# A change to a kernel

A Trainium2 kernel in Tile. Each change is traced through the code before it is run; then its result is given, and at the end why.

## The inputs

From the reference program:

~~~python
D_MODEL = 1024
BATCH = 1
SEQ = 512
DEPTH = 2
ATTN_HEADS = 16
ATTN_KV_HEADS = 4
ATTN_GROUP = ATTN_HEADS // ATTN_KV_HEADS
ATTN_HEAD_DIM = 64
ATTN_Q_DIM = ATTN_HEADS * ATTN_HEAD_DIM
ATTN_KV_DIM = ATTN_KV_HEADS * ATTN_HEAD_DIM
ATTN_IN_DIM = ATTN_Q_DIM + 2 * ATTN_KV_DIM
WINDOW = 128
ATTN_BLOCK = 128
ROPE_DIM = ATTN_HEAD_DIM // 4
ROPE_THETA = 500000.0
GDN_QK_HEADS = 8
GDN_V_HEADS = 16
GDN_HEAD_K = 128
GDN_HEAD_V = 128
GDN_CONV = 4
GDN_CHUNK = 64
GDN_KEY_DIM = GDN_QK_HEADS * GDN_HEAD_K
GDN_VAL_DIM = GDN_V_HEADS * GDN_HEAD_V
GDN_QKV_DIM = 2 * GDN_KEY_DIM + GDN_VAL_DIM
GDN_IN_DIM = GDN_QKV_DIM + GDN_VAL_DIM + 2 * GDN_V_HEADS
D_FF = 3 * D_MODEL
FFN_CONV = 3
N_ATTN_LAYERS = (DEPTH + 1) // 2
N_GDN_LAYERS = DEPTH // 2
EPS = 1e-6
kernel_name = "hybrid_swa_sink_gdn_convffn"
~~~

The reference program's inputs, by name, type and shape:

~~~text
x: float32 [1, 512, 1024]
positions: int32 [1, 512]
mixer_norm: float32 [2, 1024]
ffn_norm: float32 [2, 1024]
attn_w_in: float32 [1, 1024, 1536]
attn_q_gain: float32 [1, 64]
attn_k_gain: float32 [1, 64]
attn_sinks: float32 [1, 16]
attn_w_out: float32 [1, 1024, 1024]
gdn_w_in: float32 [1, 1024, 6176]
gdn_conv: float32 [1, 4, 4096]
gdn_a_log: float32 [1, 16]
gdn_dt_bias: float32 [1, 16]
gdn_norm: float32 [1, 128]
gdn_w_out: float32 [1, 2048, 1024]
ffn_w_up: float32 [2, 1024, 6144]
ffn_conv: float32 [2, 3, 3072]
ffn_conv_b: float32 [2, 3072]
ffn_w_down: float32 [2, 3072, 1024]
~~~

## The kernel

This version passes the check below. Parts that the changes do not touch are left out, as marked.

~~~python
import heapq
from contextlib import ExitStack
import numpy as np
import concourse.bass as bass
import concourse.tile as tile
from concourse import bacc, mybir
from concourse.bass_utils import run_bass_kernel_spmd
F32 = mybir.dt.float32
F32R = mybir.dt.float32r
I32 = mybir.dt.int32
AF = mybir.ActivationFunctionType
ALU = mybir.AluOpType
AX = mybir.AxisListType
P = 128
T = 512
NB = 4
D = 1024
KT = 8
EPS = 1e-6
def layout(x, positions, mixer_norm, ffn_norm, attn_w_in, attn_q_gain, attn_k_gain, attn_sinks,
           attn_w_out, gdn_w_in, gdn_conv, gdn_a_log, gdn_dt_bias, gdn_norm, gdn_w_out,
           ffn_w_up, ffn_conv, ffn_conv_b, ffn_w_down):
    c = np.ascontiguousarray
    a = {}
    a["xT"] = c(x[0].T.reshape(KT, P, T))
# ... lines 26 to 34 left out
    w = attn_w_in[0]
    w = np.concatenate([w[:, 1024:1280], w[:, :512], w[:, 1280:], w[:, 512:1024]], axis=1)
    a["win"] = c(w.reshape(2, 4, P, 6, 256).transpose(3, 0, 2, 1, 4)).reshape(6, 2, P, 1024)
    wo = attn_w_out[0].reshape(2, 2, 4, 64, D).transpose(0, 2, 1, 3, 4).reshape(KT, P, KT, P)
    a["wout"] = c(wo.reshape(2, 4, P, KT, P).transpose(0, 3, 2, 1, 4)).reshape(2, KT, P, 512)
    a["rows"] = c(np.concatenate([attn_q_gain[0], attn_k_gain[0], attn_sinks[0]]))
    a["pos"] = c(positions[0].reshape(NB, P).T)
    a["freq"] = (500000.0 ** (-np.arange(0, 16, 2, dtype=np.float64) / 16)).astype(np.float32)
    i, j = np.arange(P)[:, None], np.arange(2 * P)[None]
    a["band"] = np.where((i + P - j >= 0) & (i + P - j < P), 0.0, -1e30).astype(np.float32)
    a["cols"] = c(np.concatenate(cols, axis=1))
    w = gdn_w_in[0].reshape(KT, P, -1).transpose(1, 0, 2)
    a["gin"] = c(w[:, :, :6144].reshape(P, KT, 48, P).transpose(2, 0, 1, 3)).reshape(48, P, 1024)
    a["gba"] = c(w[:, :, 6144:]).reshape(P, KT * 32)
    a["gout"] = c(gdn_w_out[0].reshape(4, 4, P, 4, 2, P).transpose(0, 3, 2, 4, 1, 5)).reshape(4, 4, P, 1024)
    a["grow"] = c(np.concatenate([gdn_a_log[0], gdn_dt_bias[0]]))
    a["tri"] = c(np.triu(np.ones((P, P), np.float32)))
    a["low"] = np.where(np.arange(P)[None] < np.arange(P)[:, None], -1e30, 0.0).astype(np.float32)
    a["ident"] = np.eye(P, dtype=np.float32)
    r = np.arange(P)
    sel = [(r // 16 == n) for n in range(NB)] + [(r < 64) & (r % 16 == h) for h in range(16)]
    a["sel"] = c(np.stack(sel, axis=1).astype(np.float32))
    return a
C_MIX, C_FFN, C_FCONV, C_GCONV, C_GN, C_FB, C_END = 0, 16, 32, 176, 304, 305, 353
class Builder:
    def __init__(self, tc, ctx, ins, out):
        self.tc, self.nc, self.ins, self.out = tc, tc.nc, ins, out
        pool = lambda name, bufs, **kw: ctx.enter_context(tc.tile_pool(name=name, bufs=bufs, **kw))
        self.const = pool("const", 1)
        self.wp = pool("wp", 3)
        self.big = pool("big", 36)
        self.tmp = pool("tmp", 8)
        self.small = pool("small", 3)
        self.gx = pool("gx", 1)
        self.ps = pool("ps", 8, space=bass.MemoryType.PSUM)
        self.aux = tc.nc.sync
        self.queue, self.now, self.seq = [], 0, 0
        self.dram = pool("dram", 1, space=bass.MemoryType.DRAM)
        nc = self.nc
        self.cols = self.const.tile([P, C_END], F32, name="cols")
        self.ident = self.const.tile([P, P], F32, name="ident")
        self.ones = self.const.tile([P, 1], F32, name="ones")
        nc.vector.memset(self.ones, 1.0)
    def spawn(self, gen, delay=0):
        self.seq += 1
        heapq.heappush(self.queue, (self.now + delay, self.seq, gen))
    def pump(self, w=1):
        self.now += w
        while self.queue and self.queue[0][0] <= self.now:
            gen = heapq.heappop(self.queue)[2]
            try:
                self.spawn(gen, next(gen) or 1)
            except StopIteration:
                pass
    def until(self, done):
        while not done():
            assert self.queue
            self.pump()
    def drain(self):
        while self.queue:
            self.pump()
    def psum(self):
        return self.ps.tile([P, 512], F32, tag="ps", name="ps")
    def t2(self, dt=F32):
        return self.tmp.tile([P, T], dt, tag="t2", name="t2")
    def a2(self, dt=F32R):
        return self.big.tile([P, T], dt, tag="a2", name="a2")
    def col(self, i):
        return self.cols[:, i:i + 1]
    def weight(self, src, cols=1024, parts=1):
        nc = self.nc
        raw = self.wp.tile([P, 1024], F32, tag="raw", name="raw")
        hi = self.wp.tile([P, 1024], F32R, tag="whi", name="whi")
        lo = self.wp.tile([P, 1024], F32R, tag="wlo", name="wlo")
        w = cols // parts
        for i in range(parts):
            s = slice(i * w, (i + 1) * w)
            nc.sync.dma_start(raw[:, s], src[:, s])
            nc.scalar.copy(hi[:, s], raw[:, s])
            nc.vector.tensor_tensor(lo[:, s], raw[:, s], hi[:, s].bitcast(F32), op=ALU.subtract)
        return hi, lo
    def split(self, src, hi, lo):
        nc = self.nc
        nc.scalar.copy(hi, src)
        nc.vector.tensor_tensor(lo, src, hi.bitcast(F32), op=ALU.subtract)
    def mm3(self, ps, w, x, first, last):
        mm = self.nc.tensor.matmul
        mm(ps, w[0], x[0], start=first, stop=False)
        mm(ps, w[0], x[1], start=False, stop=False)
        mm(ps, w[1], x[0], start=False, stop=last)
    def dense(self, ps, hi, lo, x, n=KT, w=P, grain=2):
        for k in range(n):
            s = slice(k * w, (k + 1) * w)
            self.mm3(ps, (hi[:, s], lo[:, s]), x[k], k == 0, k == n - 1)
            if k % grain == grain - 1:
                self.pump(grain / 2)
    def rsqrt(self, y, x, n):
        nc = self.nc
        t = self.small.tile([P, 64], F32, tag="nt", name="nt")[:, :n]
        nc.vector.tensor_scalar(t.bitcast(I32), x.bitcast(I32), 1, None, op0=ALU.logical_shift_right)
        nc.vector.tensor_scalar(y.bitcast(I32), t.bitcast(I32), -1.0, float(0x5F3759DF), op0=ALU.mult, op1=ALU.add)
        nc.vector.tensor_scalar(x, x, -0.5, None, op0=ALU.mult)
        for _ in range(3):
            nc.vector.tensor_tensor(t, y, y, op=ALU.mult)
            nc.vector.tensor_tensor(t, t, x, op=ALU.mult)
            nc.vector.scalar_tensor_tensor(y, t, 1.5, y, op0=ALU.add, op1=ALU.mult)
    def norm_tile(self, h, m, gain):
        self.norm_square(h, m)
        self.norm_split(h, m, gain)
    def norm_square(self, h, m):
        nc = self.nc
        if m == 0:
            self.acc = self.t2()
            nc.scalar.activation(self.acc, h, AF.Square)
        else:
            sq = self.t2()
            nc.scalar.activation(sq, h, AF.Square)
            nc.vector.tensor_tensor(self.acc, self.acc, sq, op=ALU.add)
    def norm_split(self, h, m, gain):
        nc = self.nc
        if m == 0:
            self.u = []
        hi, lo = self.a2(), self.a2()
        g = self.col(gain + m)
        nc.scalar.activation(hi, h, AF.Copy, scale=g)
        nc.vector.scalar_tensor_tensor(lo, h, g, hi.bitcast(F32), op0=ALU.mult, op1=ALU.subtract)
        self.u.append((hi, lo))
    def norm_end(self, wait=2):
# ... lines 163 to 166 left out
        for t in range(NB):
            nc.tensor.matmul(ps[:, t:t + 1], acc[:, t * P:(t + 1) * P], self.ones, start=True, stop=True)
        v = self.small.tile([P, NB], F32, tag="rv", name="rv")
        nc.vector.tensor_scalar(v, ps[:, :NB], 1.0 / D, EPS, op0=ALU.mult, op1=ALU.add)
        r = self.small.tile([P, NB], F32, tag="rc", name="rc")
# ... lines 172 to 174 left out
        for t in range(NB):
            nc.tensor.matmul(pb[:, t * P:(t + 1) * P], r[:, t:t + 1].to_broadcast([P, P]), self.ident,
                             start=True, stop=True)
        bc = self.tmp.tile([P, T], F32, tag="rbc", name="rbc", bufs=1)
        nc.scalar.copy(bc, pb)
        self.rc, self.bc = r, bc
    def normalise(self, h, m, gain):
        nc = self.nc
        t = self.t2()
        nc.vector.tensor_tensor(t, h, self.bc, op=ALU.mult)
        hi, lo = self.a2(), self.a2()
        g = self.col(gain + m)
        nc.scalar.activation(hi, t, AF.Copy, scale=g)
        nc.vector.scalar_tensor_tensor(lo, t, g, hi.bitcast(F32), op0=ALU.mult, op1=ALU.subtract)
        self.u.append((hi, lo))
    def ffn(self, l, h, after):
        nc = self.nc
        u = self.u
        for third in range(3):
            act = []
            for j in range(third * 8, third * 8 + 8):
                gu = []
                for b in range(2):
                    hi, lo = self.weight(self.ins["up"][l, j, b])
                    ps = self.psum()
                    self.dense(ps, hi, lo, u)
# ... lines 201 to 204 left out
                nc.vector.tensor_tensor(g, gu[0], self.bc, op=ALU.mult)
                nc.scalar.activation(y, g, AF.Identity, bias=self.col(C_FB + l * 24 + j), scale=self.col(cw + 2))
                nc.vector.scalar_tensor_tensor(y[:, 1:], g[:, :T - 1], self.col(cw + 1), y[:, 1:], op0=ALU.mult, op1=ALU.add)
                nc.vector.scalar_tensor_tensor(y[:, 2:], g[:, :T - 2], self.col(cw), y[:, 2:], op0=ALU.mult, op1=ALU.add)
# ... lines 209 to 211 left out
                nc.vector.tensor_tensor(t, t, y, op=ALU.mult)
                hi, lo = self.a2(), self.a2()
                self.split(t, hi, lo)
                act.append((hi, lo))
# ... lines 216 to 222 left out
    def rope(self):
        nc = self.nc
        n = NB * 8
        V = nc.vector
        new = lambda: self.ax.tile([P, n], F32, tag="ra", name="ra", bufs=10)
        pos = self.ax.tile([P, NB], I32, name="pos", bufs=1)
        nc.sync.dma_start(pos, self.ins["pos"])
        fr = self.ax.tile([P, 8], F32, name="fr", bufs=1)
        nc.sync.dma_start(fr, self.ins["freq"].partition_broadcast(P))
        pf = self.ax.tile([P, NB], F32, name="pf", bufs=1)
# ... lines 233 to 240 left out
        c3 = float(np.float32(tp - c1 - c2))
        def nearest(x, scale):
            o = new()
            V.tensor_scalar(o, x, scale, magic, op0=ALU.mult, op1=ALU.add)
            V.tensor_scalar(o, o, -magic, None, op0=ALU.add)
            return o
        def wrap(r, k):
            for cc in (c1, c2, c3):
                V.scalar_tensor_tensor(r, k, -cc, r, op0=ALU.mult, op1=ALU.add)
# ... lines 250 to 264 left out
        A = nearest(ang, 1.0 / 4096)
        B = new()
# ... lines 267 to 273 left out
        V.tensor_tensor(B, B, r0, op=ALU.add)
        V.tensor_tensor(B, B, r1, op=ALU.add)
        wrap(B, nearest(B, 1.0 / tp))
        C = new()
# ... lines 278 to 280 left out
        self.cc = self.ax.tile([P, NB, 2, 8], F32, name="cc", bufs=1)
        self.sn = self.ax.tile([P, NB, 2, 8], F32, name="sn", bufs=1)
# ... lines 283 to 290 left out
    def attn_setup(self):
        nc = self.nc
        rows = self.ax.tile([P, 144], F32, name="rows", bufs=1)
        nc.sync.dma_start(rows, self.ins["rows"].partition_broadcast(P))
        self.rows = rows
        self.gcol = self.ax.tile([P, 2], F32, name="gcol", bufs=1)
# ... lines 297 to 301 left out
        self.band = self.ax.tile([P, 2 * P], F32, name="band", bufs=1)
        nc.sync.dma_start(self.band, self.ins["band"])
        self.rope()
    def qk_norm(self, pss, dst, gain):
        nc = self.nc
        V = nc.vector
        th = lambda t: t.rearrange("p (t h) -> p t h", h=4)
        ss = self.small.tile([P, 64], F32, tag="ss", name="ss")[:, :16]
        f = self.small.tile([P, 64], F32, tag="ss2", name="ss2")[:, :16]
        r2 = self.small.tile([P, NB], F32, tag="r2", name="r2")
        rt = self.rc.unsqueeze(2).broadcast_to([P, NB, 4])
        V.tensor_tensor(r2, self.rc, self.rc, op=ALU.mult)
# ... lines 314 to 322 left out
        V.tensor_tensor(th(ss), th(ss), r2.unsqueeze(2).broadcast_to([P, NB, 4]), op=ALU.mult)
        V.tensor_scalar(ss, ss, EPS, None, op0=ALU.add)
        self.rsqrt(f, ss, 16)
        V.tensor_tensor(th(f), th(f), rt, op=ALU.mult)
        g = self.rows[:, gain:gain + 16].unsqueeze(1).unsqueeze(1).broadcast_to([P, 2, 4, 16])
        for i in range(2):
# ... lines 329 to 335 left out
            tm = self.ax.tile([P, 2, 4, 16], F32, tag="rt", name="rt", bufs=2)
# ... lines 337 to 345 left out
    def attn(self, h, after):
# ... lines 347 to 350 left out
        self.ax = stack.enter_context(self.tc.tile_pool(name="ax", bufs=2))
        kT = [at.tile([P, T], F32, tag="a2", name="a2") for _ in range(4)]
        v = self.ax.tile([P, NB, 256], F32, tag="v", name="v", bufs=1)
        qT, ao, ready = {}, {}, set()
        def post(c, pss):
            while self.bc is None:
                yield 0.5
            if c == 3:
                for t in range(NB):
                    nc.scalar.activation(v[:, t], pss[t // 2][:, (t % 2) * 256:(t % 2) * 256 + 256], AF.Copy, scale=self.rc[:, t:t + 1])
                ready.add("v")
                return
            qn = self.ax.tile([P, 2, 8, 64], F32, tag="qn", name="qn", bufs=2)
            self.qk_norm(pss, qn, 64 if c == 0 else 0)
            qv = qn.rearrange("p i (t h) d -> p (i t) h d", h=4)
            if c == 0:
                kd = self.ax.tile([P, NB, 4, 2, 64], F32, tag="kd", name="kd", bufs=1)
                for i in range(2):
                    (nc.scalar.copy if i else nc.vector.tensor_copy)(kd[:, :, :, i], qv)
            yield 8 if c == 0 else 6
            dst = kT if c == 0 else [at.tile([P, T], F32, tag="a2", name="a2") for _ in range(2)]
            for i, x in enumerate(dst):
                pt = self.psum()
                for t in range(NB):
                    a = kd[:, t, i] if c == 0 else qv[:, t, 2 * i:2 * i + 2]
                    nc.tensor.transpose(pt[:, t * P:(t + 1) * P], a.rearrange("p h d -> p (h d)"), self.ident)
                nc.scalar.activation(x, pt, AF.Copy, scale=self.gcol[:, (c == 0):(c == 0) + 1])
                yield 1
            if c:
# ... lines 380 to 382 left out
        def lane(i):
            sc, pT = {}, {}
            for x in range(NB + 2):
                if x >= 2:
# ... lines 387 to 389 left out
                    if n == 0:
                        ao[i] = [(self.a2(), self.a2()) for _ in range(4)]
                    po = self.psum()
                    both = [pT.pop((n, j)) for j in range(2)]
                    for b in range(len(both[0])):
                        for j in range(2):
                            self.attn_values(n, 2 * i + j, both[j], v, po, b)
                    for g in range(4):
                        s = slice(n * P, (n + 1) * P)
# ... lines 399 to 414 left out
        def lanes():
            for i in range(2):
                yield from lane(i)
        for c in range(6):
            W = self.W0 if c == 0 else [self.weight(self.ins["win"][c, kp]) for kp in range(2)]
# ... lines 420 to 434 left out
        for i in range(2):
            self.until(lambda: ("o", i) in ready)
            for m in range(KT):
                hi, lo = self.weight(self.ins["wout"][i, m], 512)
                ps = self.psum()
                self.dense(ps, hi, lo, ao[i], 4, grain=1)
# ... lines 441 to 444 left out
    def attn_scores(self, n, kv, qT, kT):
        nc = self.nc
        W = P if n == 0 else 2 * P
        k0 = 0 if n == 0 else (n - 1) * P
        sc = self.ax.tile([P, 4, 2 * P], F32, tag="sc", name="sc", bufs=4)
        mx = self.small.tile([P, 4], F32, tag="mx", name="mx")
        nm = self.small.tile([P, 4], F32, tag="nm", name="nm")
        sm = self.small.tile([P, 4], F32, tag="sm", name="sm")
        es = self.small.tile([P, 4], F32, tag="es", name="es")
        sink = self.rows[:, 128 + kv * 4:128 + kv * 4 + 4]
        pss = [self.psum(), self.psum()]
        for g in range(4):
            r = slice((g % 2) * 64, (g % 2) * 64 + 64)
            nc.tensor.matmul(pss[g % 2][:, (g // 2) * W:(g // 2) * W + W], qT[g // 2][r, n * P:(n + 1) * P],
                             kT[r, k0:k0 + W], start=True, stop=True)
        for g in range(4):
            nc.vector.tensor_tensor_reduce(sc[:, g, :W], pss[g % 2][:, (g // 2) * W:(g // 2) * W + W],
                                           self.band[:, 2 * P - W:], 1.0, sink[:, g:g + 1], ALU.add, ALU.max, mx[:, g:g + 1])
        nc.vector.tensor_scalar(nm, mx, -1.0, None, op0=ALU.mult)
        nc.vector.tensor_tensor(es, sink, mx, op=ALU.subtract)
        nc.scalar.activation(es, es, AF.Exp)
        for g in range(4):
            nc.scalar.activation(sc[:, g, :W], sc[:, g, :W], AF.Exp, bias=nm[:, g:g + 1], accum_out=sm[:, g:g + 1])
        nc.vector.tensor_tensor(sm, sm, es, op=ALU.add)
        nc.vector.reciprocal(sm, sm)
        for g in range(4):
            (nc.gpsimd if g % 2 else nc.vector).tensor_scalar(sc[:, g, :W], sc[:, g, :W], sm[:, g:g + 1], None, op0=ALU.mult)
        return sc
    def attn_turn(self, n, sc):
        nc = self.nc
        out = []
        for b in range(1 if n == 0 else 2):
            pt = self.psum()
            for g in range(4):
                nc.tensor.transpose(pt[:, g * P:(g + 1) * P], sc[:, g, b * P:(b + 1) * P], self.ident)
            pT = self.ax.tile([P, T], F32, tag="pT", name="pT", bufs=6)
            nc.scalar.copy(pT, pt)
            out.append(pT)
        return out
    def attn_values(self, n, kv, pT, v, po, b):
        j, last = kv % 2, len(pT) - 1
        blk = n - last + b
        self.nc.tensor.matmul(po[j * 64:j * 64 + 64, :], v[:, blk, kv * 64:kv * 64 + 64], pT[b], start=b == 0, stop=b == last,
                              skip_group_check=True)
    def in_tile(self, j, u):
        hi, lo = self.weight(self.ins["gin"][j])
        ps = self.psum()
        self.dense(ps, hi, lo, u, grain=1)
        return ps
    def conv(self, j, ps, dst, raw=False):
        nc = self.nc
        g = ps
        if raw:
            g = self.t2()
            nc.vector.tensor_tensor(g, ps, self.bc, op=ALU.mult)
        cw = C_GCONV + j * 4
        nc.scalar.activation(dst, g, AF.Copy, scale=self.col(cw + 3))
        for i in range(1, 4):
            nc.vector.scalar_tensor_tensor(dst[:, i:], g[:, :T - i], self.col(cw + 3 - i), dst[:, i:], op0=ALU.mult, op1=ALU.add)
        nc.scalar.activation(dst, dst, AF.Silu)
    def turn(self, src):
        pt = self.psum()
        for n in range(NB):
            s = slice(n * P, (n + 1) * P)
            self.nc.tensor.transpose(pt[:, s], src[:, s], self.ident)
        return pt
    def hub(self, name, h=16):
        return self.gx.tile([P, NB, h], F32, name=name, bufs=1)
    def gates(self, u, ready):
        nc, gx = self.nc, self.gx
        V = nc.vector
        flat = lambda t: t.rearrange("p n h -> p (n h)")
        tri = gx.tile([P, P], F32, name="tri")
        low = gx.tile([P, P], F32, name="low")
        sel = gx.tile([P, 20], F32, name="sel")
        full = gx.tile([P, P], F32, name="full")
        grow = gx.tile([P, 32], F32, name="grow")
        self.aux.dma_start(tri, self.ins["tri"])
        self.aux.dma_start(low, self.ins["low"])
        self.aux.dma_start(sel, self.ins["sel"])
        self.aux.dma_start(grow, self.ins["grow"].partition_broadcast(P))
        V.memset(full, 1.0)
        self.lowr, self.identr = gx.tile([P, P], F32R, name="lowr"), gx.tile([P, P], F32R, name="identr")
        self.selr = gx.tile([P, 16], F32R, name="selr")
        nc.scalar.copy(self.lowr, low)
        nc.scalar.copy(self.identr, self.ident)
        nc.scalar.copy(self.selr, sel[:, 4:])
        hi, lo = self.weight(self.ins["gba"], 256)
        ps = self.psum()
        for k in range(KT):
            s = slice(k * 32, (k + 1) * 32)
            self.mm3(ps[:32], (hi[:, s], lo[:, s]), u[k], k == 0, k == KT - 1)
        ba = self.t2()
        V.tensor_tensor(ba[:32], ps[:32], self.bc[:32], op=ALU.mult)
        yield 2
        pt = self.psum()
        for t in range(NB):
            nc.tensor.transpose(pt[:, t * 32:(t + 1) * 32], ba[:32, t * P:(t + 1) * P], self.ident[:32, :32])
        pv = pt[:, :128].rearrange("p (n c) -> p n c", c=32)
        self.beta, x = self.hub("beta"), self.hub("gx")
        beta = self.beta
        V.tensor_scalar(beta, pv[:, :, 0:16], -1.0, 87.0, op0=ALU.mult, op1=ALU.min)
        V.tensor_tensor(x, pv[:, :, 16:32], grow[:, 16:32].unsqueeze(1).broadcast_to([P, NB, 16]), op=ALU.add)
        nc.scalar.activation(beta, beta, AF.Exp)
        V.tensor_scalar(beta, beta, 1.0, None, op0=ALU.add)
        V.reciprocal(beta, beta)
        ea = gx.tile([P, 16], F32, name="ea")
        nc.scalar.activation(ea, grow[:, 0:16], AF.Exp)
        e, q, s2 = self.hub("ge"), self.hub("gq"), self.hub("gs2")
        V.scalar_tensor_tensor(e, x, -1.0, x, op0=ALU.mult, op1=ALU.max)
        nc.scalar.activation(e, e, AF.Exp, scale=-1.0)
        V.tensor_scalar(q, e, 2.0, None, op0=ALU.add)
        V.reciprocal(q, q)
        V.tensor_tensor(e, e, q, op=ALU.mult)
        V.tensor_tensor(s2, e, e, op=ALU.mult)
        V.tensor_scalar(q, s2, 1.0 / 15, None, op0=ALU.mult)
        yield 2
        for d in (13, 11, 9, 7, 5, 3):
            V.scalar_tensor_tensor(q, q, 1.0 / d, s2, op0=ALU.add, op1=ALU.mult)
        V.scalar_tensor_tensor(q, q, 1.0, e, op0=ALU.add, op1=ALU.mult)
        V.tensor_scalar(x, x, 0.0, None, op0=ALU.max)
        V.scalar_tensor_tensor(x, q, 2.0, x, op0=ALU.mult, op1=ALU.add)
        V.scalar_tensor_tensor(x, x, -1.0, ea.unsqueeze(1).broadcast_to([P, NB, 16]), op0=ALU.mult, op1=ALU.mult)
        yield 2
        ps = self.psum()
        nc.tensor.matmul(ps[:, 0:64], tri, flat(x), start=True, stop=True)
        nc.tensor.matmul(ps[:, 64:128], full, flat(x), start=True, stop=True)
        both = gx.tile([P, 2, NB, 16], F32, name="both")
        self.gc, self.e1 = both[:, 0], both[:, 1]
        self.e2, self.egl = self.hub("e2"), self.hub("egl")
        pf = ps[:, :128].rearrange("p (i n h) -> p i n h", i=2, n=NB)
        V.tensor_copy(self.gc, pf[:, 0])
        V.tensor_tensor(self.e2, pf[:, 1], self.gc, op=ALU.subtract)
        nc.scalar.activation(self.e1, self.gc, AF.Exp)
        nc.scalar.activation(self.e2, self.e2, AF.Exp)
        nc.scalar.activation(self.egl, pf[:, 1], AF.Exp)
        yield 2
        pt = self.psum()
        nc.tensor.transpose(pt[:, 0:P], both.rearrange("p i n h -> p (i n h)"), self.ident)
        bt = gx.tile([P, P], F32, name="bt")
        V.tensor_copy(bt, pt[:, 0:P])
        self.rows2 = [self.a2().rearrange("p (n c) -> p n c", n=NB) for _ in range(2)]
        hi, lo = self.rows2
        for n in range(NB):
            nc.scalar.activation(hi[:, n], bt, AF.Copy, scale=sel[:, n:n + 1])
            V.scalar_tensor_tensor(lo[:, n], bt, sel[:, n:n + 1], hi[:, n].bitcast(F32), op0=ALU.mult, op1=ALU.subtract)
        self.ngc = self.hub("ngc")
        V.tensor_scalar(self.ngc, self.gc, -1.0, None, op0=ALU.mult)
        self.rowd = self.dram.tile([2, NB, 16, P], F32, name="rowd")
        self.aux.dma_start(self.rowd.rearrange("i n h c -> (i n h) c"), bt)
        ready.add("gates")
    def inv_norm(self, ss, name):
        r = self.hub(name, 8)
        self.nc.vector.tensor_scalar(ss, ss, EPS, None, op0=ALU.add)
        self.rsqrt(r.rearrange("p n h -> p (n h)"), ss.rearrange("p n h -> p (n h)"), 32)
        return r
    def gdn(self, h, hd, stack, after):
        nc, gx = self.nc, self.gx
        V = nc.vector
        dram = lambda nm, sh: self.dram.tile(sh, F32, name=nm)
        four = lambda t: t.rearrange("p (n c) -> p n c", n=NB)
        ready = set()
        u, self.u = self.u, []
        d = self.d = {nm: dram(nm + "d", [8, P, 2, NB, P]) for nm in ("v", "z", "D")}
        d["kt"] = dram("ktd", [8, P, T])
# ... lines 610 to 612 left out
        kT, qT = self.kT, self.qT = [], []
        ss = {"k": self.hub("ssk", 8), "q": self.hub("ssq", 8)}
        self.ssk, self.ssq = ss["k"], ss["q"]
        def post_qk(nm, j, ps):
            x = self.a2(F32)
            (kT if nm == "k" else qT).append(x)
            self.conv(j + (8 if nm == "k" else 0), ps, x, nm == "k")
            yield 7 if nm == "k" else 10
            pt = self.turn(x)
            if nm == "k":
                t = self.t2()
                nc.scalar.copy(t, pt)
                nc.scalar.dma_start(d["kt"][j], t)
            junk = self.t2()
# ... lines 627 to 630 left out
        def post_v(hh, ps):
            x = self.t2()
            self.conv(16 + hh, ps, x)
            yield 7
            pt = self.turn(x)
            vb = self.t2()
            for n in range(NB):
                s = slice(n * P, (n + 1) * P)
                nc.scalar.activation(vb[:, s], pt[:, s], AF.Copy, scale=self.beta[:, n, hh:hh + 1])
            nc.scalar.dma_start(d["v"][hh // 2, :, hh % 2], four(vb))
            ready.add(("v", hh))
# ... lines 642 to 649 left out
        st = ExitStack()
        sp = st.enter_context(self.tc.tile_pool(name="sp", bufs=1, reuse_waits="tile"))
        sy = ExitStack()
        xp = sy.enter_context(self.tc.tile_pool(name="xp", bufs=1, side="right", reuse_waits="tile"))
        X = xp.tile([P, 2, 32, 32], F32, name="X")
        self.spawn(self.decays(sp, X, ready))
        self.spawn(self.solve(xp, X, ready))
        outs = {}
        def enter():
            if "systems" in ready and "rx" not in ready:
                ready.add("rx")
                st.close()
                rx = st.enter_context(self.tc.tile_pool(name="rx", bufs=2, reuse_waits="tile"))
                self.spawn(self.recur(rx, ready, outs))
        count = {"z": 0, "q": 0, "v": 0}
        self.live, self.started = 26, 0
        def tile_in(nm):
            j = count[nm]
            count[nm] += 1
            if nm == "q":
                self.live += 1
                assert self.live <= 36
                self.spawn(post_qk("q", j, self.in_tile(j, un)))
            elif nm == "v":
                self.spawn(post_v(j, self.in_tile(16 + j, un)))
            else:
                ps = self.in_tile(32 + j, un)
                z = self.t2()
                nc.scalar.copy(z, ps)
                nc.scalar.dma_start(d["z"][j // 2, :, j % 2], four(z))
            enter()
# ... lines 681 to 685 left out
        def part(ps, m, W, q, ks):
            hi, lo = W
            for k in ks:
                s = slice((m % 2 * 4 + k) * P, (m % 2 * 4 + k + 1) * P)
                self.mm3(ps, (hi[:, s], lo[:, s]), outs[4 * q + k], k == 0, k == 3)
                self.pump(0.5)
        def end(ps, m, q):
            V.tensor_tensor(hp[m], hp[m], ps, op=ALU.add)
            if q == 3:
                after(m, hp[m])
        rest, r, g = "qvv" * 6, 0, 0
        while r < len(rest) or g < 12:
            q = g // 4
            if r < len(rest) and (r < 3 * self.started or not have(4 * q + 4)):
                tile_in(rest[r])
                r += 1
                if r == len(rest):
                    self.live -= 16
            elif have(4 * q + 4):
                if g == 0:
# ... lines 706 to 709 left out
                W = self.weight(self.ins["gout"][q, g % 4])
# ... lines 711 to 715 left out
                if g % 4 == 0:
                    self.live -= 8
            else:
                self.pump(0.5)
        self.until(lambda: have(14))
        begun = []
        for m in range(4):
            if m % 2 == 0:
                W = self.weight(self.ins["gout"][3, m // 2])
# ... lines 725 to 728 left out
        for m in range(KT):
# ... lines 730 to 732 left out
            else:
                if m % 2 == 0:
                    W = self.weight(self.ins["gout"][3, m // 2])
# ... lines 736 to 740 left out
    def decays(self, sp, X, ready):
        nc = self.nc
        V = nc.vector
        d, gc = self.d, None
        while "gates" not in ready or ("k", 7) not in ready:
            yield 1
        gc = self.gc
        self.rk = rk = self.inv_norm(self.ssk, "rk")
        pair = lambda t: t.unsqueeze(3).broadcast_to([P, NB, 8, 2])
        heads = lambda t: t.rearrange("p n (k j) -> p n k j", j=2)
        self.nbk, self.ca, self.ck = nbk, ca, ck = self.hub("nbk"), self.hub("ca"), self.hub("ck")
        V.tensor_tensor(heads(nbk), heads(self.beta), pair(rk), op=ALU.mult)
        V.tensor_scalar(nbk, nbk, -1.0, None, op0=ALU.mult)
        V.tensor_tensor(ca, nbk, self.e1, op=ALU.mult)
        V.tensor_tensor(heads(ck), heads(self.e2), pair(rk), op=ALU.mult)
        yield 3
        pt = self.psum()
        nc.tensor.transpose(pt[:64, 0:P], nbk.rearrange("p n h -> p (n h)"), self.ident)
        bt = self.gx.tile([64, P], F32, name="bt2")
        V.tensor_copy(bt, pt[:64, 0:P])
        for m in range(2):
            self.aux.dma_start(d["bk"][m].rearrange("h n c -> n h c"), bt[:, m * 64:m * 64 + 64])
        low4 = self.lowr.unsqueeze(1).broadcast_to([P, NB, P])
        for hk in range(8):
            kk = self.psum()
            for n in range(NB):
                s = slice(n * P, (n + 1) * P)
                nc.tensor.matmul(kk[:, s], self.kT[hk][:, s], self.kT[hk][:, s], start=True, stop=True)
            D = sp.tile([P, 2, NB, P], F32, tag="D", name="D", bufs=2)
            for j in range(2):
                h = 2 * hk + j
                pd = self.psum()
                one = self.selr[:, h:h + 1].to_broadcast([P, P])
                nc.tensor.matmul(pd, self.identr, low4, start=True, stop=False)
                nc.tensor.matmul(pd, one, self.rows2[0], start=False, stop=False)
                nc.tensor.matmul(pd, one, self.rows2[1], start=False, stop=True)
                for n in range(NB):
                    nc.scalar.activation(D[:, j, n], pd[:, n * P:(n + 1) * P], AF.Exp, bias=self.ngc[:, n, h:h + 1])
            nc.scalar.dma_start(d["D"][hk], D)
            yield 2
            kd = sp.tile([P, 2, NB, P], F32, tag="kd", name="kd", bufs=2)
            for n in range(NB):
                V.scalar_tensor_tensor(kd[:, :, n], kk[:, n * P:(n + 1) * P].unsqueeze(1).broadcast_to([P, 2, P]), rk[:, n, hk:hk + 1],
                                       D[:, :, n], op0=ALU.mult, op1=ALU.mult)
            for m in range(2):
                for i in range(2):
                    q = slice(m * 64 + i * 32, m * 64 + i * 32 + 32)
                    self.aux.dma_start(d["X"][m, 8 * hk:8 * hk + 8, i].rearrange("(j n) s c -> s j n c", j=2), kd[q, :, :, q])
            self.aux.dma_start(d["kk"][:, 2 * hk:2 * hk + 2], kd)
            yield 2
        self.live -= 2
        ready.add("systems")
    def solve(self, sp, X, ready):
        nc = self.nc
        V = nc.vector
        d = self.d
        while "systems" not in ready:
            yield 1
        bk = sp.tile([P, 2, 32], F32, name="bk")
        for m in range(2):
            ms = slice(m * 64, m * 64 + 64)
            self.aux.dma_start(bk[ms], d["bk"][m].rearrange("h n (i c) -> (h n) i c", i=2))
        self.aux.dma_start(X, d["X"].rearrange("m p i s c -> (m p) i s c"))
        for i in range(2):
            V.tensor_tensor(X[:, i], X[:, i], bk[:, i:i + 1].broadcast_to([P, 32, 32]), op=ALU.mult)
        yield 1
        for j in range(1, 31):
            w = 31 - j
            tm = sp.tile([P, 480], F32, name="tm")[:, :2 * j * w].rearrange("p (i s c) -> p i s c", i=2, c=w)
            V.tensor_tensor(tm, X[:, :, :j, j:j + 1].broadcast_to([P, 2, j, w]),
                            X[:, :, j:j + 1, j + 1:].broadcast_to([P, 2, j, w]), op=ALU.mult)
            V.tensor_tensor(X[:, :, :j, j + 1:], X[:, :, :j, j + 1:], tm, op=ALU.add)
            yield 1
        nc.gpsimd.memset(X.rearrange("p i s c -> p i (s c)")[:, :, ::33], 1.0)
        self.aux.dma_start(d["T"].rearrange("m p i s c -> (m p) i s c"), X)
        for i in range(2):
            for b in range(2):
                nat = sp.tile([P, 16, 32], F32, tag="nat", name="nat", bufs=3)
                cs = slice(b * 16, b * 16 + 16)
                nc.scalar.copy(nat, X[:, i, :, cs].rearrange("p s c -> p c s"))
                nc.scalar.dma_start(d["N"].rearrange("m p i c s -> (m p) i c s")[:, i, cs], nat)
        ready.add("solved")
    def recur(self, rx, ready, outs):
        sets = {0: (yield from self.prologue(rx, 0, ready))}
        def rest(pro, hk):
            sets[hk] = yield from pro
        for hk in range(8):
            while hk not in sets or (hk > 1 and ("o", 2 * hk - 4) not in ready):
                yield 0.5
            self.started = hk + 1
            chain = self.chain(rx, hk, sets[hk])
            pro = self.prologue(rx, hk + 1, ready) if hk < 7 else None
            o, step = None, 0
            while o is None:
                try:
                    w = next(chain)
                except StopIteration as e:
                    o, w = e.value, 0.5
                if pro is not None and (step == 0 or step > 2):
                    try:
                        next(pro)
                    except StopIteration as e:
                        sets[hk + 1], pro = e.value, None
                step += 1
                if o is None:
                    yield w
            if pro is not None:
                self.spawn(rest(pro, hk + 1))
            self.live -= 2
            self.spawn(self.epilogue(rx, hk, sets.pop(hk)[5], o, ready, outs))
    def prologue(self, rx, hk, ready):
        nc = self.nc
        V = nc.vector
        d = self.d
        hs = slice(2 * hk, 2 * hk + 2)
        big = lambda nm, bufs=2: rx.tile([P, 2, NB, P], F32, tag=nm, name=nm, bufs=bufs)
        TT, D, vb, kk = big("TT"), big("D"), big("vb"), big("kk", 1)
        NT = rx.tile([P, 2, NB, 64], F32, tag="NT", name="NT", bufs=1)
        kd = rx.tile([P, 2, NB - 1, P], F32, tag="kd", name="kd", bufs=2)
        qd = rx.tile([P, NB - 1, 2, P], F32, tag="qd", name="qd", bufs=2)
        mo = self.small.tile([P, 2, NB], F32, tag="mo", name="mo")
        have_v = lambda: ("v", 2 * hk) in ready and ("v", 2 * hk + 1) in ready
        early = have_v()
        nc.gpsimd.memset(TT, 0.0)
        nc.gpsimd.memset(NT[0:32, :, :, 32:64], 0.0)
        self.aux.dma_start(qd, self.rowd[1, 1:, hs].partition_broadcast(P))
        for j in range(2):
            self.aux.dma_start(kd[:, j], d["kt"][hk].rearrange("p (n c) -> p n c", n=NB)[:, :NB - 1])
        self.aux.dma_start(kk, d["kk"][:, hs])
        if "solved" not in ready:
            while "solved" not in ready:
                yield 1
            yield 4
        for a in range(3):
            q = slice(a * 32, a * 32 + 32)
            c = slice(32, 64) if a == 1 else slice(0, 32)
            nc.gpsimd.dma_start(NT[q, :, :, c].rearrange("p j n c -> p (j n) c"),
                               d["N"][a // 2, 8 * hk:8 * hk + 8, a % 2].rearrange("p c s -> c p s"))
        for a in range(4):
            q = slice(a * 32, a * 32 + 32)
            nc.gpsimd.dma_start(TT[q, :, :, q].rearrange("p j n c -> p (j n) c"),
                               d["T"][a // 2, 8 * hk:8 * hk + 8, a % 2].rearrange("p s c -> s p c"))
        self.aux.dma_start(D, d["D"][hk])
        if early:
            self.aux.dma_start(vb, d["v"][hk])
        yield 4 if hk else 16
        for j in range(2):
            ck = self.ck[:, :NB - 1, 2 * hk + j].unsqueeze(2).broadcast_to([P, NB - 1, P])
            nc.gpsimd.tensor_tensor(kd[:, j], kd[:, j], ck, op=ALU.mult)
        jn = [(j, n) for j in range(2) for n in range(NB)]
        px = self.psum()
        x1 = rx.tile([P, 2, NB, 32], F32, tag="x1", name="x1", bufs=1)
        for i, (j, n) in enumerate(jn):
            for m in range(2):
                a0, a1 = slice(m * 64, m * 64 + 32), slice(m * 64 + 32, m * 64 + 64)
                nc.tensor.matmul(px[a1, i * 32:i * 32 + 32], kk[a0, j, n, a1], NT[a0, j, n, 0:32], start=True, stop=True)
        nb = self.nbk[:, :, hs].rearrange("p n j -> p j n").unsqueeze(3)
        for m in range(2):
            a1 = slice(m * 64 + 32, m * 64 + 64)
            V.tensor_tensor(x1[a1], px[a1, :256].rearrange("p (j n c) -> p j n c", j=2, n=NB),
                            nb[a1].broadcast_to([32, 2, NB, 32]), op=ALU.mult)
        yield 1.5
        pt = self.psum()
        for i, (j, n) in enumerate(jn):
            for m in range(2):
                a0, a1 = slice(m * 64, m * 64 + 32), slice(m * 64 + 32, m * 64 + 64)
                nc.tensor.matmul(pt[a0, i * 32:i * 32 + 32], x1[a1, j, n], TT[a1, j, n, a1], start=True, stop=True)
            nc.tensor.matmul(pt[32:64, i * 32:i * 32 + 32], TT[32:64, j, n, 32:64], x1[32:64, j, n], start=True, stop=True)
        view = lambda p, w: p.rearrange("p (j n c) -> p j n c", j=2, n=NB)
        nc.scalar.copy(TT[0:32, :, :, 32:64], view(pt[0:32, :256], 32))
        nc.vector.tensor_copy(NT[32:64, :, :, 0:32], view(pt[32:64, :256], 32))
        nc.scalar.copy(TT[64:96, :, :, 96:128], view(pt[64:96, :256], 32))
        yield 1
        while ("q", hk) not in ready:
            yield 0.5
        for j in range(2):
            nc.gpsimd.tensor_tensor(qd[:, :, j], self.qT[hk][:, P:].rearrange("p (n c) -> p n c", c=P), qd[:, :, j], op=ALU.mult)
        qk = self.psum()
        for n in range(NB):
            s = slice(n * P, (n + 1) * P)
            nc.tensor.matmul(qk[:, s], self.kT[hk][:, s], self.qT[hk][:, s], start=True, stop=True)
        for n in range(NB):
            V.scalar_tensor_tensor(D[:, :, n], qk[:, n * P:(n + 1) * P].unsqueeze(1).broadcast_to([P, 2, P]), self.rk[:, n, hk:hk + 1],
                                   D[:, :, n], op0=ALU.mult, op1=ALU.mult)
        yield 1
        px = self.psum()
        for i, (j, n) in enumerate(jn):
            nc.tensor.matmul(px[64:128, i * 64:i * 64 + 64], kk[0:64, j, n, 64:128], NT[0:64, j, n], start=True, stop=True)
        x2 = rx.tile([P, 2, NB, 64], F32, tag="x2", name="x2", bufs=1)
        V.tensor_tensor(x2[64:128], view(px[64:128, :], 64), nb[64:128].broadcast_to([64, 2, NB, 64]), op=ALU.mult)
        yield 1.5
        pt = self.psum()
        for i, (j, n) in enumerate(jn):
            nc.tensor.matmul(pt[0:64, i * 64:i * 64 + 64], x2[64:128, j, n], TT[64:128, j, n, 64:128], start=True, stop=True)
        nc.scalar.copy(TT[0:64, :, :, 64:128], view(pt[0:64, :], 64))
        if not early:
            while not have_v():
                yield 0.5
            self.aux.dma_start(vb, d["v"][hk])
            yield 3
        else:
            yield 1
        return TT, D, vb, kd, qd, mo
    def chain(self, rx, hk, tiles):
        nc = self.nc
        V = nc.vector
        mm = nc.tensor.matmul
        TT, qk, vb, kd, qd, mo = tiles
        S = rx.tile([P, 2, P], F32, tag="S", name="S", bufs=2)
        o = [self.psum() for _ in range(2)]
        col = lambda j: slice(j * P, (j + 1) * P)
        both = lambda p: p[:, :2 * P].rearrange("p (j c) -> p j c", j=2)
        for n in range(NB):
# ... lines 954 to 964 left out
            vn = rx.tile([P, 2, P], F32, tag="vn", name="vn", bufs=2)
# ... lines 966 to 983 left out
    def epilogue(self, rx, hk, mo, o, ready, outs):
        nc = self.nc
        V = nc.vector
        four = lambda x: x.rearrange("p (n c) -> p n c", n=NB)
        z = rx.tile([P, 2, T], F32, tag="z", name="z", bufs=1)
# ... lines 989 to 994 left out
        rs = self.small.tile([P, 2, NB], F32, tag="rs", name="rs")
        ep = self.small.tile([P, NB], F32, tag="ep", name="ep")
# ... lines 997 to 1017 left out
    def load_h(self, stack):
        pool = stack.enter_context(self.tc.tile_pool(name="hp", bufs=1, side="right", reuse_waits="tile"))
        return [pool.tile([P, T], F32, name=f"h{m}") for m in range(KT)]
    def run(self, stages):
# ... lines 1022 to 1047 left out
        for i, s in enumerate(stages):
# ... lines 1049 to 1052 left out
            if s == "gdn":
                hd = self.dram.tile([KT, P, T], F32, name="hd")
# ... lines 1055 to 1063 left out
        stack.close()
def build(tc, ins, out, stages=("attn", "ffn0", "gdn", "ffn1")):
    with ExitStack() as ctx:
        Builder(tc, ctx, ins, out).run(stages)
def kernel(**inputs):
    arrays = layout(**{k: np.asarray(v) for k, v in inputs.items()})
    nc = bacc.Bacc("TRN2", target_bir_lowering=False, num_devices=1)
    ins = {k: nc.dram_tensor(f"in_{k}", v.shape, mybir.dt.from_np(v.dtype), kind="ExternalInput").ap()
           for k, v in arrays.items()}
    out = nc.dram_tensor("out_h", (KT, P, T), F32, kind="ExternalOutput").ap()
    with tile.TileContext(nc) as tc:
        build(tc, ins, out)
    r = run_bass_kernel_spmd(nc, [{f"in_{k}": v for k, v in arrays.items()}], core_ids=[0])
    return np.ascontiguousarray(r.results[0]["out_h"].reshape(D, T).T)[None]
~~~

## The check

Each version is built for the chip and then run in the instruction-level simulator with its race detector on. The run must end, and the outputs must be finite and agree with the reference within bounds. A version can fail by a data race, a semaphore race, a deadlock, NaN or inf, wrong values, a read of memory that it has not written, or a refusal by the build. The simulator fills memory that was never written with NaN and refuses most reads of bytes that still belong to an earlier tile. Tile gives a tile its slot at its first write; tiles of one tag take their slots in the order in which the code first writes them, while other ready work may be reordered; a deadlock over slots is found when the kernel is built. The race detector takes semaphore waits and drains, with what follows from them, as order. Queue order serves between TensorE's matmuls and transposes, except in the row-tile case below; on another engine it does not order a compute instruction's write after an earlier compute instruction's read, whatever the distance. It also counts as data races, when nothing orders them, two engines on one PSUM bank and 32-partition quadrant, reads included; two matmuls from different row tiles of one tiling mode into one bank and quadrant; and two Pool instructions in which different Q7 cores both read or both write the same 16 partitions, the cores being counted from each operand's start partition. A wait on an engine's compute instruction covers its earlier compute instructions. Most reads of SBUF or PSUM bytes last written under another tensor's name are refused, padding included.

## Change 1, to the kernel above

~~~diff
--- before.py
+++ after.py
@@ -49,10 +49,9 @@
     a["gout"] = c(gdn_w_out[0].reshape(4, 4, P, 4, 2, P).transpose(0, 3, 2, 4, 1, 5)).reshape(4, 4, P, 1024)
     a["grow"] = c(np.concatenate([gdn_a_log[0], gdn_dt_bias[0]]))
     a["tri"] = c(np.triu(np.ones((P, P), np.float32)))
-    a["low"] = np.where(np.arange(P)[None] < np.arange(P)[:, None], -1e30, 0.0).astype(np.float32)
     a["ident"] = np.eye(P, dtype=np.float32)
     r = np.arange(P)
-    sel = [(r // 16 == n) for n in range(NB)] + [(r < 64) & (r % 16 == h) for h in range(16)]
+    sel = [(r % 64 // 16 == n) for n in range(NB)] + [(r % 16 == h) for h in range(16)]
     a["sel"] = c(np.stack(sel, axis=1).astype(np.float32))
     return a
 C_MIX, C_FFN, C_FCONV, C_GCONV, C_GN, C_FB, C_END = 0, 16, 32, 176, 304, 305, 353
@@ -515,19 +514,14 @@
         V = nc.vector
         flat = lambda t: t.rearrange("p n h -> p (n h)")
         tri = gx.tile([P, P], F32, name="tri")
-        low = gx.tile([P, P], F32, name="low")
         sel = gx.tile([P, 20], F32, name="sel")
         full = gx.tile([P, P], F32, name="full")
         grow = gx.tile([P, 32], F32, name="grow")
         self.aux.dma_start(tri, self.ins["tri"])
-        self.aux.dma_start(low, self.ins["low"])
         self.aux.dma_start(sel, self.ins["sel"])
         self.aux.dma_start(grow, self.ins["grow"].partition_broadcast(P))
         V.memset(full, 1.0)
-        self.lowr, self.identr = gx.tile([P, P], F32R, name="lowr"), gx.tile([P, P], F32R, name="identr")
         self.selr = gx.tile([P, 16], F32R, name="selr")
-        nc.scalar.copy(self.lowr, low)
-        nc.scalar.copy(self.identr, self.ident)
         nc.scalar.copy(self.selr, sel[:, 4:])
         hi, lo = self.weight(self.ins["gba"], 256)
         ps = self.psum()
@@ -569,29 +563,28 @@
         ps = self.psum()
         nc.tensor.matmul(ps[:, 0:64], tri, flat(x), start=True, stop=True)
         nc.tensor.matmul(ps[:, 64:128], full, flat(x), start=True, stop=True)
-        both = gx.tile([P, 2, NB, 16], F32, name="both")
-        self.gc, self.e1 = both[:, 0], both[:, 1]
+        both = gx.tile([P, 3, NB, 16], F32, name="both")
+        self.gc, self.e1 = both[:, 1], both[:, 2]
         self.e2, self.egl = self.hub("e2"), self.hub("egl")
         pf = ps[:, :128].rearrange("p (i n h) -> p i n h", i=2, n=NB)
-        V.tensor_copy(self.gc, pf[:, 0])
+        V.tensor_copy(both[:, 0:2], pf[:, 0:1].broadcast_to([P, 2, NB, 16]))
         V.tensor_tensor(self.e2, pf[:, 1], self.gc, op=ALU.subtract)
         nc.scalar.activation(self.e1, self.gc, AF.Exp)
         nc.scalar.activation(self.e2, self.e2, AF.Exp)
         nc.scalar.activation(self.egl, pf[:, 1], AF.Exp)
         yield 2
         pt = self.psum()
-        nc.tensor.transpose(pt[:, 0:P], both.rearrange("p i n h -> p (i n h)"), self.ident)
-        bt = gx.tile([P, P], F32, name="bt")
-        V.tensor_copy(bt, pt[:, 0:P])
-        self.rows2 = [self.a2().rearrange("p (n c) -> p n c", n=NB) for _ in range(2)]
-        hi, lo = self.rows2
+        nc.tensor.transpose(pt[:, 0:P], both[:, 0:2].rearrange("p i n h -> p (i n h)"), self.ident)
+        nc.tensor.transpose(pt[:, P:2 * P], both[:, 1:3].rearrange("p i n h -> p (i n h)"), self.ident)
+        bt = gx.tile([P, 2, P], F32, name="bt")
+        V.tensor_copy(bt, pt[:, 0:2 * P].rearrange("p (i c) -> p i c", i=2))
+        self.rows2 = rows = self.a2().rearrange("p (n c) -> p n c", n=NB)
         for n in range(NB):
-            nc.scalar.activation(hi[:, n], bt, AF.Copy, scale=sel[:, n:n + 1])
-            V.scalar_tensor_tensor(lo[:, n], bt, sel[:, n:n + 1], hi[:, n].bitcast(F32), op0=ALU.mult, op1=ALU.subtract)
-        self.ngc = self.hub("ngc")
-        V.tensor_scalar(self.ngc, self.gc, -1.0, None, op0=ALU.mult)
+            nc.scalar.activation(rows[:, n], bt[:, 0], AF.Copy, scale=sel[:, n:n + 1])
+        for n in range(NB):
+            V.scalar_tensor_tensor(rows[64:, n], bt[64:, 0], sel[64:, n:n + 1], rows[64:, n].bitcast(F32), op0=ALU.mult, op1=ALU.subtract)
         self.rowd = self.dram.tile([2, NB, 16, P], F32, name="rowd")
-        self.aux.dma_start(self.rowd.rearrange("i n h c -> (i n h) c"), bt)
+        self.aux.dma_start(self.rowd.rearrange("i n h c -> (i n h) c"), bt[:, 1])
         ready.add("gates")
     def inv_norm(self, ss, name):
         r = self.hub(name, 8)
@@ -662,7 +655,7 @@
                 rx = st.enter_context(self.tc.tile_pool(name="rx", bufs=2, reuse_waits="tile"))
                 self.spawn(self.recur(rx, ready, outs))
         count = {"z": 0, "q": 0, "v": 0}
-        self.live, self.started = 26, 0
+        self.live, self.started = 25, 0
         def tile_in(nm):
             j = count[nm]
             count[nm] += 1
@@ -760,7 +753,6 @@
         V.tensor_copy(bt, pt[:64, 0:P])
         for m in range(2):
             self.aux.dma_start(d["bk"][m].rearrange("h n c -> n h c"), bt[:, m * 64:m * 64 + 64])
-        low4 = self.lowr.unsqueeze(1).broadcast_to([P, NB, P])
         for hk in range(8):
             kk = self.psum()
             for n in range(NB):
@@ -771,13 +763,12 @@
                 h = 2 * hk + j
                 pd = self.psum()
                 one = self.selr[:, h:h + 1].to_broadcast([P, P])
-                nc.tensor.matmul(pd, self.identr, low4, start=True, stop=False)
-                nc.tensor.matmul(pd, one, self.rows2[0], start=False, stop=False)
-                nc.tensor.matmul(pd, one, self.rows2[1], start=False, stop=True)
-                for n in range(NB):
-                    nc.scalar.activation(D[:, j, n], pd[:, n * P:(n + 1) * P], AF.Exp, bias=self.ngc[:, n, h:h + 1])
+                nc.tensor.matmul(pd, one, self.rows2, start=True, stop=True)
+                V.tensor_tensor(D[:, j], pd.rearrange("p (n c) -> p n c", n=NB), gc[:, :, h:h + 1].broadcast_to([P, NB, P]), op=ALU.subtract)
+                nc.gpsimd.affine_select(D[:, j], D[:, j], [[0, NB], [1, P]], ALU.is_ge, -1e30, base=0, channel_multiplier=-1)
+            nc.scalar.activation(D, D, AF.Exp)
             nc.scalar.dma_start(d["D"][hk], D)
-            yield 2
+            yield 3
             kd = sp.tile([P, 2, NB, P], F32, tag="kd", name="kd", bufs=2)
             for n in range(NB):
                 V.scalar_tensor_tensor(kd[:, :, n], kk[:, n * P:(n + 1) * P].unsqueeze(1).broadcast_to([P, 2, P]), rk[:, n, hk:hk + 1],
@@ -787,8 +778,8 @@
                     q = slice(m * 64 + i * 32, m * 64 + i * 32 + 32)
                     self.aux.dma_start(d["X"][m, 8 * hk:8 * hk + 8, i].rearrange("(j n) s c -> s j n c", j=2), kd[q, :, :, q])
             self.aux.dma_start(d["kk"][:, 2 * hk:2 * hk + 2], kd)
-            yield 2
-        self.live -= 2
+            yield 1
+        self.live -= 1
         ready.add("systems")
     def solve(self, sp, X, ready):
         nc = self.nc
~~~

### Trace

1. The diff, hunk by hunk.
 - `layout`: the `low` input goes; the selectors become `(r % 64 // 16 == n)` and `(r % 16 == h)` over all 128 rows.
 - `gates`, setup: tiles `low`, `lowr`, `identr`, their DMA and copies go.
 - `gates`, tail: `both` grows to `[P, 3, NB, 16]`; two transposes go into one `pt`; `bt` becomes `[P, 2, P]`; `rows2` becomes one `a2` tile; `ngc` goes; `rowd` is written from `bt[:, 1]`.
 - `gdn`: `self.live` starts at 25.
 - `decays`: `low4` goes; one matmul fills `pd`; a VectorE subtract, a Pool `affine_select` and one Exp over both heads of `D` follow; yields become 3 and 1; `self.live -= 1`.

2. Removed names. `low`, `lowr`, `identr` and `ngc` were read only in the printed `gates` and `decays` lines, all of which change. `ins` is built from `arrays.items()`, so no input dangles. Parts of `chain`, `gdn` and `run` are left out; nothing printed points at these names there.

3. Layout of `both`. `self.gc, self.e1 = both[:, 1], both[:, 2]`. The copy `both[:, 0:2] <- pf[:, 0:1].broadcast_to([P, 2, NB, 16])` writes planes 0 and 1 with gc. The Exp writes plane 2 before the second transpose reads `both[:, 1:3]`. Is any plane unwritten when read? Transpose one reads planes 0 and 1, transpose two planes 1 and 2; all three are written. Each slice is 2*4*16 = 128 contiguous columns, so the regrouping is legal.

4. PSUM of `pt`. Columns 0:128 and 128:256 take 1024 bytes of one 2 KiB bank. Does the second transpose damage the first result? The Trainium skill's PSUM page says that starting a group clears bits and not data, and nothing accumulates here. Both use the whole array, so there are no different row tiles. `V.tensor_copy(bt, ...)` reads columns 0:256 after both. Columns 256 and up stay unread.

5. `bt`. `bt[:, 0]` holds gc at row n*16+h and again at row 64+n*16+h. `bt[:, 1]` holds gc in rows 0 to 63 and e1 in rows 64 to 127. `rowd` is viewed as `(i n h) c`, so `rowd[0]` is gc and `rowd[1]` is e1. The prologue reads `self.rowd[1, 1:, hs]`, still e1.

6. `rows2` by values. ScalarE writes `rows[:, n] = round(bt[:, 0] * sel[:, n])` on all partitions. VectorE then rewrites `rows[64:, n]` as the product minus the rounded value. For n = 0, rows 0 to 15 hold hi and rows 64 to 79 hold lo; other rows are 0. For n = 3 these are rows 48 to 63 and 112 to 127. Every element gets its first write from ScalarE, so the in-place read is of written bytes under the same name.

7. Is that VectorE operation legal? `bt[64:, 0]`, `sel[64:, n:n + 1]`, `rows[64:, n]` and the output all start at partition 64. The VectorE page's hang needs two SBUF tensor inputs starting in different quadrants; both start in quadrant 2. Output and second input are the same access pattern, element for element. ScalarE to VectorE is a dependency within one tile, which Tile guards.

8. The matmul in `decays`. `one` is `selr[:, h]` broadcast, 1 on rows with r % 16 == h. For h = 5, n = 2 the nonzero addends are row 37 (hi) and row 101 (lo). So `pd[p, n*128+c]` is gc[c, n, h] as hi plus lo, the same two addends as before, added in one pass. `start=True, stop=True` on 512 fp32 columns is one bank. No precision term is lost.

9. Subtract and mask. `gc[:, :, h:h + 1].broadcast_to([P, NB, P])` is `[128, 4, 128]`, matching `pd` and `D[:, j]`; `gc = self.gc` is set after the wait on "gates". One input is PSUM and one SBUF, within the one-PSUM-input limit. The result is gc[c] - gc[p]; formerly bias `-gc` did this. The select value is 0*n + c - p, kept at >= 0, else -1e30. The removed `low` gave -1e30 where column < row: the same set. At p = 0 all stay; at p = 127 only c = 127 stays. Exp of -1e30 gives 0 as it did before, and discarded positive differences are replaced before Exp.

10. Pool legality. `affine_select` touches only SBUF `D`; PSUM is read by VectorE. Input and output both start at partition 0, so each core handles its own 16 partitions. The j = 0 and j = 1 calls use disjoint columns. The Trainium skill does not describe this instruction's argument order; the positional order out, in, pattern, compare, fill is taken as written, which leaves a small build risk.

11. Order on `D`. Chain: VectorE write, Pool rewrite, ScalarE Exp over both j, DMA out, VectorE read for `kd`. Each is a tracked dependency on the same tile. With `bufs=2`, hk = 2 reuses the slot of hk = 0. Could the VectorE subtract of hk = 2 overwrite before VectorE's `kd` reads of hk = 0, since queue order does not count? The slot's release depends on all accessors, those reads and the DMA included, and Tile tracks write-after-read. There is also a chain in code order: Pool's wait on the hk = 1 subtract covers the hk = 0 `kd` reads, ScalarE waits on Pool, and the hk = 1 `kd` reads wait on ScalarE before the hk = 2 subtract follows. The reuse is ordered.

12. PSUM slots. Per hk: `kk`, then two `pd`, as before. `kk` is held over 3 units and not 2, so more projection tiles may be written in between. Can this close a cycle over 8 slots? The `kk` readers read `D`, `rk` and `kk`; of PSUM tiles `D` needs only the two `pd`, first written right after `kk`. No later PSUM tile is required, so the release always comes. The total of 4 units per hk is unchanged.

13. The `live` count. It was 16 `un` + 8 `kT` + 2 rows = 26; now 16 + 8 + 1 = 25. Subtracting 1 at the end of `decays` gives 24, as 26 - 2 did. The `a2` pool of 36 slots carries one tile fewer.

14. Space. Three 512-byte tiles and `ngc` (256 bytes) leave `gx`; `bt` adds 512 and `both` 256. The sum shrinks.

15. Weighing. No fault was found in values, initialisation, ordering, slots or space. The riskiest new access is the VectorE write into the recycled `D` slot, closed by the tile release and by the ScalarE wait ahead of the `kd` reads. Remaining doubt is the `affine_select` call form. The forecast is a pass.

Verdict before the run: it passes the check (chance of passing: 86 in 100).

### Result

The version passed the check. It also gave the right result on a Trainium2 chip.

## Why change 1 passed

A near version produced NaN or inf:

~~~text
NonfiniteError: dt.float32@ps_5902_set+128:[[512, 128], [1, 128]]_acted has 282 nonfinite elements, 1.72119140625%
~~~

From that version to this one:

~~~diff
--- before.py
+++ after.py
@@ -584,6 +584,4 @@
         for n in range(NB):
             V.scalar_tensor_tensor(rows[64:, n], bt[64:, 0], sel[64:, n:n + 1], rows[64:, n].bitcast(F32), op0=ALU.mult, op1=ALU.subtract)
-        self.ngc = self.hub("ngc")
-        V.tensor_scalar(self.ngc, self.gc, -1.0, None, op0=ALU.mult)
         self.rowd = self.dram.tile([2, NB, 16, P], F32, name="rowd")
         self.aux.dma_start(self.rowd.rearrange("i n h c -> (i n h) c"), bt[:, 1])
@@ -767,9 +765,9 @@
                 one = self.selr[:, h:h + 1].to_broadcast([P, P])
                 nc.tensor.matmul(pd, one, self.rows2, start=True, stop=True)
-                for n in range(NB):
-                    nc.scalar.activation(D[:, j, n], pd[:, n * P:(n + 1) * P], AF.Exp, bias=self.ngc[:, n, h:h + 1])
-                nc.gpsimd.affine_select(D[:, j], D[:, j], [[0, NB], [1, P]], ALU.is_ge, 0.0, base=0, channel_multiplier=-1)
+                V.tensor_tensor(D[:, j], pd.rearrange("p (n c) -> p n c", n=NB), gc[:, :, h:h + 1].broadcast_to([P, NB, P]), op=ALU.subtract)
+                nc.gpsimd.affine_select(D[:, j], D[:, j], [[0, NB], [1, P]], ALU.is_ge, -1e30, base=0, channel_multiplier=-1)
+            nc.scalar.activation(D, D, AF.Exp)
+            nc.scalar.dma_start(d["D"][hk], D)
             yield 3
-            nc.scalar.dma_start(d["D"][hk], D)
             kd = sp.tile([P, 2, NB, P], F32, tag="kd", name="kd", bufs=2)
             for n in range(NB):
~~~

The dangerous place is the upper limit of Exp. In `gates`, `x` ends as a softplus times `-1.0` and `ea`, so it is not positive, and the `tri` matmul makes `gc` a falling running sum. For column c below row p, gc[c] - gc[p] is therefore positive and can pass fp32's exp range.

This version writes the difference by `op=ALU.subtract`, then `affine_select(..., ALU.is_ge, -1e30, ...)` replaces every such element, and only then `nc.scalar.activation(D, D, AF.Exp)` runs. What Exp sees is at most about 0, or -1e30, which gives 0. The earlier kernel had the same protection: `nc.tensor.matmul(pd, self.identr, low4, ...)` put -1e30 into PSUM before Exp.

The near version ran Exp straight from `pd` with `bias=self.ngc[...]`, and selected 0.0 afterwards. Its message names an activation output from a PSUM tile at +128 with 128 by 128 elements, which is the slice `pd[:, n * P:(n + 1) * P]` at n = 1; 282 of 16384 is 1.7212%. The simulator stopped at Exp, before the select could overwrite those elements. The rule comes from the code's arithmetic and the message. What the chip would do with the near version is not run.

The trace in hindsight. The forecast was right. Step 9 decided it: the kept set c - p >= 0 and "discarded positive differences are replaced before Exp". It did not spell out that those differences could overflow, and step 15 named the `D` slot as the riskiest access instead of this order. 

Step 10 took the argument order of `affine_select` on trust; the pass settles that the call builds and, with right values, keeps the intended triangle. Steps 2 and 13 rested partly on left-out lines of `gdn`, `chain` and `run`. The pass also leaves no fault over the slot reuse of steps 11 and 12 in the runs made.

To carry over. When a mask moves across an Exp, check that entries to be discarded are made very negative before Exp, because a select afterwards leaves the overflow itself in place for the simulator to report.
